# A change to a kernel

A Trainium2 kernel in Tile. Each change is traced through the code before it is run; then its result is given, and at the end why.

## The inputs

From the reference program:

~~~python
D_MODEL = 1024
BATCH = 1
SEQ = 512
DEPTH = 2
D_FF = 2816
MLSTM_HEADS = 4
MLSTM_HEAD_DIM = 64
MLSTM_WIDTH = MLSTM_HEADS * MLSTM_HEAD_DIM
MLSTM_CHUNK = 64
SSM_HEADS = 8
SSM_HEAD_DIM = 64
SSM_WIDTH = SSM_HEADS * SSM_HEAD_DIM
SSM_STATE = 128
SSM_GROUPS = 2
SSM_CONV = 4
SSM_CONV_DIM = SSM_WIDTH + 2 * SSM_GROUPS * SSM_STATE
SSM_CHUNK = 128
DIFF_HEADS = 4
DIFF_QK_DIM = 32
DIFF_V_DIM = 64
DIFF_WIDTH = DIFF_HEADS * DIFF_V_DIM
Q_BLOCK = 128
REL_BUCKETS = 32
REL_MAX_DIST = 128
D_MIX = MLSTM_WIDTH + SSM_WIDTH + DIFF_WIDTH
IN_SPLIT_SIZES = (MLSTM_WIDTH, MLSTM_WIDTH, MLSTM_WIDTH, MLSTM_WIDTH, MLSTM_HEADS, MLSTM_HEADS,
                  SSM_WIDTH, SSM_CONV_DIM, SSM_HEADS,
                  2 * DIFF_HEADS * DIFF_QK_DIM, 2 * DIFF_HEADS * DIFF_QK_DIM, DIFF_WIDTH)
D_IN = sum(IN_SPLIT_SIZES)
NORM_EPS = 1e-6
kernel_name = 'hymba_style_mlstm_ssd_diffattn_macaron'
~~~

The reference program's inputs, by name, type and shape:

~~~text
x: float32 [1, 512, 1024]
ffn1_norm_w: float32 [2, 1024]
ffn1_w_gate: float32 [2, 1024, 2816]
ffn1_w_up: float32 [2, 1024, 2816]
ffn1_w_down: float32 [2, 2816, 1024]
mix_norm_w: float32 [2, 1024]
w_in: float32 [2, 1024, 3344]
mlstm_gate_bias: float32 [2, 2, 4]
mlstm_norm_w: float32 [2, 256]
ssm_conv_w: float32 [2, 4, 1024]
ssm_conv_b: float32 [2, 1024]
ssm_dt_bias: float32 [2, 8]
ssm_A_log: float32 [2, 8]
ssm_D: float32 [2, 8]
ssm_norm_w: float32 [2, 512]
diff_q_norm_w: float32 [2, 2, 32]
diff_k_norm_w: float32 [2, 2, 32]
diff_lambda: float32 [2, 4, 32]
diff_subln_w: float32 [2, 64]
rel_bias: float32 [32, 4]
w_out: float32 [2, 1024, 1024]
ffn2_norm_w: float32 [2, 1024]
ffn2_w_gate: float32 [2, 1024, 2816]
ffn2_w_up: float32 [2, 1024, 2816]
ffn2_w_down: float32 [2, 2816, 1024]
~~~

## The kernel

This version passes the check below.

~~~python
import math
from contextlib import ExitStack, nullcontext
import numpy as np
import concourse.bass as bass
import concourse.tile as tile
from concourse import mybir
from concourse._compat import with_exitstack
F32 = mybir.dt.float32
F32R = mybir.dt.float32r
I32 = mybir.dt.int32
AF = mybir.ActivationFunctionType
ALU = mybir.AluOpType
AX = mybir.AxisListType
PSUM = bass.MemoryType.PSUM
DRAM = bass.MemoryType.DRAM
P = 128
S = 512
NB = S // P
DM = 1024
KD = DM // P
DFF = 2816
KF = DFF // P
DEPTH = 2
EPS = 1e-6
NEG = -1.0e30
NREL = 640
NBIG = 3
CB, RX, HB = 2, 6, 5
WHEN = ((3, 4, 6, 7, 9, 10, 12, 13), (3, 5, 7, 9, 11, 13, 15, 17))
PV_N1, PV_NM, PV_N2, PV_YW, PV_CW, PV_CB, PV_Q, PV_K, PV_N = 0, 8, 16, 24, 32, 64, 72, 73, 74
BC_GB, BC_AL, BC_D, BC_LAM, BC_N = 0, 16, 24, 32, 160
WIN_Q = KD * 272
WIN_Z, WIN_V, WIN_O = WIN_Q + 4096, WIN_Q + 8192, WIN_Q + 10240
CN_ID, CN_TRI, CN_SUF, CN_MSK, CN_N = 0, 128, 256, 384, 512
@with_exitstack
def hybrid_kernel(ctx, tc, aps, phases):
    nc = tc.nc
    pe, act, dve, pool = nc.tensor, nc.scalar, nc.vector, nc.gpsimd
    const = ctx.enter_context(tc.tile_pool(name="const", bufs=1))
    res = ctx.enter_context(tc.tile_pool(name="res", bufs=1))
    hand = ctx.enter_context(tc.tile_pool(name="hand", bufs=1))
    wp = ctx.enter_context(tc.tile_pool(name="wp", bufs=1))
    tp = ctx.enter_context(tc.tile_pool(name="tp", bufs=1))
    acc_pool = ctx.enter_context(tc.tile_pool(name="accp", bufs=3, space=PSUM))
    aux_pool = ctx.enter_context(tc.tile_pool(name="auxp", bufs=3, space=PSUM))
    sum_pool = ctx.enter_context(tc.tile_pool(name="sump", bufs=1, space=PSUM))
    side_pool = ctx.enter_context(tc.tile_pool(name="sidep", bufs=1, space=PSUM))
    dram = ctx.enter_context(tc.tile_pool(name="dram", bufs=1, space=DRAM))
    def acc():
        return acc_pool.tile([P, S], F32, name="acc", tag="acc")
    def aux():
        return aux_pool.tile([P, S], F32, name="aux", tag="aux")
    def side():
        return side_pool.tile([P, S], F32, name="side", tag="side")
    def total():
        return sum_pool.tile([P, S], F32, name="po", tag="po")
    x = [res.tile([P, S], F32, name=f"x{d}") for d in range(KD)]
    sqacc = res.tile([P, S], F32, name="sqacc")
    rsb = res.tile([P, S], F32, name="rsb")
    def handed(n, shape, dtype, name):
        return hand.tile(shape, dtype, name=name, tag=f"a{n}")
    parts = {}
    pv = const.tile([P, DEPTH * PV_N], F32, name="pv")
    cn = const.tile([P, CN_N], F32, name="cn")
    bc = const.tile([P, DEPTH * BC_N], F32, name="bc")
    ident = cn[:, CN_ID:CN_ID + P]
    tri = cn[:, CN_TRI:CN_TRI + P]
    suf = cn[:, CN_SUF:CN_SUF + P]
    ones = const.tile([P, P], F32, name="ones")
    dve.memset(ones, 1.0)
    WPC = 1024
    def load(src, soon=True):
        n = src.shape[1]
        with tc.high_priority() if soon else nullcontext():
            raw = wp.tile([P, WPC], F32, name="raw", tag="raw", bufs=4)
            nc.sync.dma_start(out=raw[:, :n], in_=src)
        return raw
    def split(raw, lo, n, eng=dve):
        with tc.high_priority():
            hi = wp.tile([P, WPC], F32R, name="whi", tag="whi", bufs=3)
            lw = wp.tile([P, WPC], F32R, name="wlo", tag="wlo", bufs=3)
            act.copy(hi[:, :n], raw[:, lo:lo + n])
            eng.tensor_tensor(lw[:, :n], raw[:, lo:lo + n], hi[:, :n].bitcast(F32), ALU.subtract)
        return hi, lw
    def mm3(out, lh, ll, rh, rl, first, last, skip=False):
        pe.matmul(out, lh, rh, start=first, stop=False, skip_group_check=skip)
        pe.matmul(out, lh, rl, start=False, stop=False, skip_group_check=skip)
        pe.matmul(out, ll, rh, start=False, stop=last, skip_group_check=skip)
    def square(d, tmp):
        if d == 0:
            act.activation(sqacc, x[d], AF.Square)
        else:
            sq = tmp()
            act.activation(sq, x[d], AF.Square)
            dve.tensor_tensor(sqacc, sqacc, sq, ALU.add)
    def prep(d, wcol, tmp):
        w = pv[:, wcol + d:wcol + d + 1]
        if d == 0:
            parts["xh"], parts["xl"] = [], []
        if d % 4 == 0:
            h4 = handed(d // 4, [P, 4, S], F32R, "xh4")
            l4 = handed(2 + d // 4, [P, 4, S], F32R, "xl4")
            parts["xh"] += [h4[:, n] for n in range(4)]
            parts["xl"] += [l4[:, n] for n in range(4)]
        xh, xl = parts["xh"][d], parts["xl"][d]
        act.activation(xh, x[d], AF.Copy, scale=w)
        dve.scalar_tensor_tensor(xl, x[d], w, xh.bitcast(F32), ALU.mult, ALU.subtract)
        square(d, tmp)
    def rstd(ssq, n, vq=None, src=None):
        shape = list(ssq.shape)
        w = 1
        for m in shape[1:]:
            w *= m
        v, q = vq or (tp.tile(shape, F32, name="rs_v", tag="rs_v%d" % w), tp.tile(shape, F32, name="rs_q", tag="rs_q%d" % w))
        dve.tensor_scalar(v, ssq if src is None else src, 1.0 / n, EPS, ALU.mult, ALU.add)
        dve.tensor_scalar(ssq.bitcast(I32), v.bitcast(I32), -0.5, float(0x5F3759DF), ALU.mult, ALU.add)
        for _ in range(3):
            dve.tensor_tensor(q, ssq, ssq, ALU.mult)
            dve.scalar_tensor_tensor(q, q, -0.5, v, ALU.mult, ALU.mult)
            dve.scalar_tensor_tensor(ssq, q, 1.5, ssq, ALU.add, ALU.mult)
    def rms_of_x():
        ps = aux()
        for j in range(NB):
            pe.matmul(ps[:, j:j + 1], sqacc[:, j * P:(j + 1) * P], ones[:, 0:1], start=True, stop=True)
        rst = tp.tile([P, NB], F32, name="rst", tag="rst", bufs=2)
        dve.tensor_copy(rst, ps[:, 0:NB])
        rstd(rst, DM)
        return rst
    def spread(rst):
        pb = aux()
        for j in range(NB):
            pe.matmul(pb[:, j * P:(j + 1) * P], rst[:, j:j + 1].broadcast_to([P, P]), ident, start=True, stop=True)
        act.copy(rsb, pb)
    STEPS = (("11", 0, "X"), ("s1", 3, "Y"), ("s2", 4, "X"), ("s4", 2, "Y"), ("s3", 5, "X"), ("12", 1, "Z"), ("22", 6, "X"))
    def ffn(l, which, nxt, first, ctx3):
        wcol = l * PV_N + (PV_N2 if which else PV_N1)
        fp = ctx3.enter_context(tc.tile_pool(name=f"f{l}{which}", bufs=1, reuse_waits="tile"))
        def cbig(name):
            return fp.tile([P, 2, 4, 256], F32, name=name, tag="c", bufs=CB)
        def tmp():
            return fp.tile([P, S], F32, name="sq", tag="sq", bufs=2)
        def loadx(src, soon=True):
            with tc.high_priority() if soon else nullcontext():
                raw = fp.tile([P, WPC], F32, name="rx", tag="rx", bufs=RX)
                nc.sync.dma_start(out=raw, in_=src)
            return raw
        def blocks_of(p):
            w = aps["wgu"][l, which, p]
            soon = not first or p > 1
            r = {"11": loadx(w[0], soon), "s1": loadx(w[2], soon)}
            with tc.high_priority() if soon else nullcontext():
                pool.dma_start(out=r["s1"], in_=w[3], accum_op=ALU.add)
            r["21"] = loadx(w[2], soon)
            r["s4"] = loadx(w[1], soon)
            r["12"] = load(w[1], soon)
            r["22"] = load(w[3], soon)
            return r
        raws0 = {}
        if first:
            with tc.high_priority():
                nc.sync.dma_start(out=pv, in_=aps["pv"])
                for n in range(2):
                    raws0[n] = load(aps["wgu"][l, which, 0, n])
                    for d in range(n, KD, 2):
                        nc.sync.dma_start(out=x[d], in_=aps["xT"][:, d, :])
                nc.sync.dma_start(out=cn, in_=aps["cn"])
                nc.sync.dma_start(out=bc, in_=aps["bc"])
            for d in range(KD):
                prep(d, wcol, tmp)
        xh, xl = parts["xh"], parts["xl"]
        xT = [handed(4 + n, [P, 4, 2, 256], F32R, f"xT{n}") for n in range(3)]
        neg = fp.tile([P, KD], F32, name="neg")
        dve.tensor_scalar(neg, pv[:, wcol:wcol + KD], -1.0, None, ALU.mult)
        t4 = fp.tile([P, 4, 256], F32, name="t4", tag="hh", bufs=HB)
        left, right = slice(0, 256), slice(256, 512)
        hF = {}
        def x_of(f, k):
            if 3 <= f < 6:
                return xT[f - 3][:, k, 0], xT[f - 3][:, k, 1]
            d, t = ((2 * k, left), (2 * k + 1, left), (2 * k + 1, right), None, None, None, (2 * k, right))[f]
            return xh[d][:, t], xl[d][:, t]
        def sums(n):
            for i in range(4):
                a, b = x[2 * i], x[2 * i + 1]
                w0, w1 = pv[:, wcol + 2 * i:wcol + 2 * i + 1], pv[:, wcol + 2 * i + 1:wcol + 2 * i + 2]
                n0, n1 = neg[:, 2 * i:2 * i + 1], neg[:, 2 * i + 1:2 * i + 2]
                if n == 0:
                    d0 = fp.tile([P, 2, 256], F32, name="d0", tag="sn", bufs=4)[:, 0]
                    dve.tensor_tensor(d0, a[:, right], a[:, left], ALU.subtract)
                    act.activation(t4[:, i], d0, AF.Copy, scale=w0)
                    v = t4[:, i]
                elif n == 1:
                    dve.scalar_tensor_tensor(t4[:, i], b[:, right], n1, t4[:, i], ALU.mult, ALU.add)
                    v = t4[:, i]
                else:
                    v = fp.tile([P, 2, 256], F32, name="t3", tag="sn", bufs=4)[:, 0]
                    act.activation(v, b[:, right], AF.Copy, scale=w1)
                    dve.scalar_tensor_tensor(v, a[:, right], n0, v, ALU.mult, ALU.add)
                hi, lo = xT[n][:, i, 0], xT[n][:, i, 1]
                act.copy(hi, v)
                dve.tensor_tensor(lo, v, hi.bitcast(F32), ALU.subtract)
        def last_sum():
            for i in range(4):
                w1 = pv[:, wcol + 2 * i + 1:wcol + 2 * i + 2]
                dve.scalar_tensor_tensor(t4[:, i], x[2 * i + 1][:, left], w1, t4[:, i], ALU.mult, ALU.add)
                hi, lo = x_of(6, i)
                act.copy(hi, t4[:, i])
                dve.tensor_tensor(lo, t4[:, i], hi.bitcast(F32), ALU.subtract)
        def rms():
            ps = side()
            tc.keep_in_program_order(pe.matmul(ps, ones, sqacc, start=True, stop=True))
            rstd(rsb, DM, (tmp(), tmp()), ps)
        def gate_up0(after):
            w = aps["wgu"][l, which, 0]
            c = cbig("c")
            ps = {}
            for n in range(4):
                m, par = divmod(n, 2)
                raw = raws0[n] if n in raws0 else load(w[n], not first)
                hi, lw = split(raw, 0, 1024)
                for s in range(2):
                    if par == 0:
                        ps[s, m] = aux() if m else acc()
                    for k in range(4):
                        cc = slice(s * 512 + k * P, s * 512 + (k + 1) * P)
                        d = 2 * k + par
                        mm3(ps[s, m], hi[:, cc], lw[:, cc], xh[d], xl[d], d == 0, d == KD - 1)
                after(n)
                if par == 1:
                    for s in range(2):
                        dve.tensor_tensor(c[:, s, 2 * m:2 * m + 2].rearrange("p a b -> p (a b)"), ps[s, m], rsb, ALU.mult)
            silu_gate(0, c)
        def gate_up(p, after):
            raws = blocks_of(p)
            c = cbig("c")
            ps, copies = {}, {}
            for n, (name, f, where) in enumerate(STEPS):
                if name in ("s2", "s3"):
                    a, b = (raws["11"], raws["s1"]) if name == "s2" else (raws["11"], raws["21"])
                    with tc.high_priority():
                        raws[name] = fp.tile([P, WPC], F32, name=name, tag="S", bufs=2)
                        dve.tensor_tensor(raws[name], a, b, ALU.subtract)
                        if name == "s2":
                            pool.dma_start(out=raws["s4"], in_=raws["s2"], accum_op=ALU.add)
                hi, lw = split(raws[name], 0, 1024)
                if name in ("11", "s1", "s2"):
                    copies[name] = fp.tile([P, 2, 256], F32, name="sn", tag="sn", bufs=4)
                for s in range(2):
                    new = (s, where) not in ps
                    if new:
                        ps[s, where] = (total() if s and p % 2 else acc()) if where == "X" else aux()
                    out = ps[s, where][:, 0:256]
                    for k in range(4):
                        cc = slice(s * 512 + k * P, s * 512 + (k + 1) * P)
                        mm3(out, hi[:, cc], lw[:, cc], *x_of(f, k), new and k == 0, k == 3, True)
                    if name in copies:
                        act.copy(copies[name][:, s], out)
                    elif name == "s4":
                        dve.tensor_tensor(c[:, s, 1], out, copies["s2"][:, s], ALU.add)
                    elif name == "s3":
                        act.copy(c[:, s, 3], out)
                    elif name == "12":
                        dve.tensor_tensor(c[:, s, 0], out, copies["11"][:, s], ALU.add)
                    else:
                        act.copy(c[:, s, 2], out)
                if name == "s3":
                    dve.tensor_tensor(c[:, :, 3], c[:, :, 3], copies["s1"], ALU.add)
                after(n)
            rb = rsb.rearrange("p (a b) -> p a b", b=256)[:, None].broadcast_to([P, 2, 2, 256])
            g, u = c[:, 0], c[:, 1]
            for t in (g, u):
                tv = t.rearrange("p (m n) t -> p m n t", m=2)
                dve.tensor_tensor(tv, tv, rb, ALU.mult)
            silu_gate(p, c)
        def silu_gate(p, c):
            g, u = c[:, 0], c[:, 1]
            act.activation(g, g, AF.Silu)
            dve.scalar_tensor_tensor(u, g, 0.5, u, ALU.mult, ALU.mult)
            hh = fp.tile([P, 4, 256], F32R, name="hh", tag="hh", bufs=HB)
            hl = fp.tile([P, 4, 256], F32R, name="hl", tag="hl", bufs=HB)
            act.copy(hh, u)
            dve.tensor_tensor(hl, u, hh.bitcast(F32), ALU.subtract)
            hF[p] = [(hh[:, 2 * n:2 * n + 2].rearrange("p a b -> p (a b)"),
                      hl[:, 2 * n:2 * n + 2].rearrange("p a b -> p (a b)")) for n in range(2)]
        def down(c, d, ps):
            fs = range(6 * c, min(6 * c + 6, KF))
            n = len(fs) * P
            raw = load(aps["wd3"][l, which, c, d] if c < 3 else aps["wd2"][l, which, d])
            hi, lw = split(raw, 0, n)
            for i, f in enumerate(fs):
                cc = slice(i * P, (i + 1) * P)
                mm3(ps, hi[:, cc], lw[:, cc], *hF[f // 2][f % 2], i == 0, i == len(fs) - 1)
            dve.tensor_tensor(x[d], ps, x[d], ALU.add)
            if c == 3:
                if nxt is None:
                    nc.sync.dma_start(out=aps["out"][:, d, :], in_=x[d])
                else:
                    prep(d, nxt[1], tmp)
        todo, bias = [], []
        for p in range(KF // 2):
            when = WHEN[p < 9]
            base = 7 * (p % 3)
            def after(n):
                if p == 0:
                    if n == 0:
                        rms()
                    if n < 3:
                        sums(n)
                    if first and n == 3:
                        bias.append(load_bias(lambda tag: fp.tile([P, WPC], F32, name="b" + tag, tag=tag, bufs=HB)))
                    return
                if p == 1 and n == 0:
                    last_sum()
                if first and p == 2 and n == 3:
                    build_bias(*bias[0])
                if first and p in (5, 6, 7, 8) and n == 1:
                    spread_bias(p - 5)
                for _ in range(when.count(base + n)):
                    if todo:
                        down(*todo.pop(0), side())
            gate_up(p, after) if p else gate_up0(after)
            if p % 3 == 2:
                todo += [(p // 3, d) for d in range(KD)]
        while todo:
            down(*todo.pop(0), side())
        for d in range(KD):
            down(3, d, aux() if d % 2 else acc())
    bias_dram = dram.tile([4, P, NREL], F32, name="bias_dram")
    row_dram = dram.tile([DEPTH, 12, S], F32, name="row_dram")
    qk_dram = dram.tile([2, 2, 2, 4, 32, S], F32, name="qk_dram")
    brow_dram = dram.tile([4, NREL], F32, name="brow_dram")
    def load_bias(big):
        oh = big("hh")[0:33, 0:NREL]
        nc.sync.dma_start(out=oh, in_=aps["oh"])
        rb = tp.tile([33, 4], F32, name="rb")
        dve.memset(rb, NEG)
        nc.sync.dma_start(out=rb[0:32], in_=aps["rel_bias"])
        dve.tensor_scalar(rb, rb, -1.0, None, ALU.mult)
        return oh, rb, big("hl")[0:4, 0:NREL]
    def build_bias(oh, rb, row):
        for a, b in ((0, 320), (320, 640)):
            ps = side()
            pe.matmul(ps[0:4, :b - a], rb, oh[:, a:b], start=True, stop=True)
            dve.tensor_copy(row[:, a:b], ps[0:4, :b - a])
        pool.dma_start(out=brow_dram, in_=row)
    def spread_bias(h):
        pool.dma_start(out=bias_dram[h], in_=brow_dram[h:h + 1].broadcast_to([P, NREL]))
    def mixer(l, nxt, ctx2):
        pvl, bcl = l * PV_N, l * BC_N
        mp = ctx2.enter_context(tc.tile_pool(name=f"mx{l}", bufs=1, reuse_waits="tile"))
        xh, xl = parts["xh"], parts["xl"]
        slots = {}
        for first, names in (
            (8, "dv0 dv1 Yd0 Yd1 xs0 xs1 BT0 BT1 CT0 CT1 st0 st1 xd0 xd1 zs0 zs1 zs2 zs3"),
            (0, "mq0 mk0 mq1 mk1 og0 og1 Ym0 Ym1 yh6 yl6"),
            (12, "xs2 xs3 yl2 yl3 yl4 yl5 st2 _ xd2"),
            (12, "yh7 yl7"),
            (22, "hl0 hl1 hl2 hl3"),
            (14, "hl4 hl5 hl6 hl7"),
            (22, "yh0 yl0 yh1 yl1"),
        ):
            for n, name in enumerate(names.split()):
                slots[name] = first + n
        late = {}
        def t2(name):
            n = slots[name]
            if n >= 8:
                return mp.tile([P, S], F32, name=name, tag=f"s{n}")
            tag = "stk" if n >= 4 else "stq"
            if tag not in late:
                late[tag] = t8("late", tag)
            return late[tag][:, n % 4]
        def t8(name, tag):
            at = {"y8": 4, "stq": 5, "stk": 6}.get(tag)
            if at is not None:
                return handed(at, [P, NB, S], F32, name)
            return mp.tile([P, NB, S], F32, name=name, tag=tag)
        def tmp(name, tag, bufs=2):
            return mp.tile([P, S], F32, name=name, tag=tag, bufs=bufs)
        def tmp0():
            return tmp("sq", "t0")
        def big(name):
            return mp.tile([P, 1280], F32, name=name, tag="big", bufs=NBIG)
        def pair(name):
            t = [t2(name + "0"), t2(name + "1")]
            return t, [t[j // 2][:, (j % 2) * 256:(j % 2) * 256 + 256] for j in range(NB)]
        def msplit(raw, lo, n):
            return split(raw, lo, n)
        def token_proj(first, n, mid=None):
            per = 512 // n
            ps = [side() if j == 3 else acc() for j in range(NB // per)]
            out = [ps[j // per][:, (j % per) * n:(j % per) * n + n] for j in range(NB)]
            pk = 4 if n == 256 else 2
            for r in range(0, KD, pk):
                raw = load(aps["win"][l][:, first + r * n:first + (r + pk) * n])
                hi, lw = msplit(raw, 0, pk * n)
                for kk in range(pk):
                    k = r + kk
                    if k == 4 and mid:
                        mid()
                    c = slice(kk * n, (kk + 1) * n)
                    for j in range(NB):
                        t = slice(j * P, (j + 1) * P)
                        mm3(out[j], xh[k][:, t], xl[k][:, t], hi[:, c], lw[:, c],
                            k == 0 and j % per == 0, k == KD - 1 and j % per == per - 1)
            return out
        def feat_proj(i):
            c, r = divmod(i, 2)
            hi, lw = msplit(load(aps["winf"][l, c][:, r * 1024:(r + 1) * 1024]), 0, 1024)
            ps = acc()
            for k in range(KD):
                cc = slice(k * P, (k + 1) * P)
                mm3(ps, hi[:, cc], lw[:, cc], xh[k], xl[k], k == 0, k == KD - 1)
            return ps
        def blocks(ap, n):
            return ap.rearrange("p (j n) -> p j n", n=n)
        rms = {}
        pg = token_proj(0, 272, lambda: rms.update(t=rms_of_x()))
        rst = rms["t"]
        spread(rst)
        rsh = mp.tile([P, NB], F32, name="rsh")
        dve.tensor_scalar(rsh, rst, 0.5, None, ALU.mult)
        _, dv = pair("dv")
        G0 = mp.tile([P, NB, 16], F32, name="G0")
        for j in range(NB):
            act.activation(dv[j], pg[j][:, 0:256], AF.Copy, scale=rst[:, j:j + 1])
            dve.tensor_scalar(G0[:, j, :], pg[j][:, 256:272], rst[:, j:j + 1], None, ALU.mult)
        lv = bc[:, bcl + BC_LAM:bcl + BC_LAM + 128].rearrange("p (a b n) -> p a b n", a=2, b=2)
        lp = mp.tile([P, 2, 32], F32, name="lp")
        dve.tensor_tensor(lp, lv[:, :, 0, :], lv[:, :, 1, :], ALU.mult)
        lam = mp.tile([P, 2], F32, name="lam")
        dve.tensor_reduce(lam, lp, AX.X, ALU.add)
        act.activation(lam, lam, AF.Exp)
        lam_init = 0.8 - 0.6 * math.exp(-0.3 * l)
        dve.scalar_tensor_tensor(lam[:, 0:1], lam[:, 0:1], lam_init, lam[:, 1:2], ALU.add, ALU.subtract)
        lam = lam[:, 0:1]
        yw = mp.tile([P, KD], F32, name="yw")
        dve.tensor_scalar(yw[:, 0:2], pv[:, pvl + PV_YW:pvl + PV_YW + 2], 0.5, None, ALU.mult)
        dve.tensor_copy(yw[:, 2:6], pv[:, pvl + PV_YW + 2:pvl + PV_YW + 6])
        dve.tensor_scalar(yw[:, 6:8], pv[:, pvl + PV_YW + 6:pvl + PV_YW + 8], 1.0 - lam_init, None, ALU.mult)
        qw = mp.tile([P, 1], F32, name="qw")
        dve.tensor_scalar(qw, pv[:, pvl + PV_Q:pvl + PV_Q + 1], -(32.0 ** -0.5), None, ALU.mult)
        kw = pv[:, pvl + PV_K:pvl + PV_K + 1]
        qk = t8("qk", "q8")
        ssq = mp.tile([P, NB, 16], F32, name="ssq")
        for n in range(2):
            pq = token_proj(WIN_Q + 2048 * n, 256)
            for j in range(NB):
                act.activation(qk[:, j, n * 256:(n + 1) * 256], pq[j], AF.Copy, scale=rst[:, j:j + 1])
        for j in range(NB):
            sq = tmp("qsq", "t0")
            act.activation(sq, qk[:, j], AF.Square)
            dve.tensor_reduce(ssq[:, j], blocks(sq, 32), AX.X, ALU.add)
        rstd(ssq, 32)
        for j in range(NB):
            v = blocks(qk[:, j], 32)
            dve.tensor_tensor(v, v, ssq[:, j, :, None].broadcast_to([P, 16, 32]), ALU.mult)
        for i in (0, 2, 1, 3):
            pt = aux()
            for j in range(NB):
                pe.transpose(pt[:, j * P:(j + 1) * P], qk[:, j, i * P:(i + 1) * P], ident)
            w = qw if i < 2 else kw
            hi = t2(f"hl{i}").bitcast(F32R)
            lo = t2(f"hl{4 + i}").bitcast(F32R)
            act.activation(hi, pt, AF.Copy, scale=w)
            dve.scalar_tensor_tensor(lo, pt, w, hi.bitcast(F32), ALU.mult, ALU.subtract)
            for n, part in enumerate((hi, lo)):
                pool.dma_start(out=qk_dram[i // 2, i % 2, n].rearrange("u p c -> (u p) c"), in_=part.bitcast(F32))
        gb = bc[:, bcl + BC_GB:bcl + BC_GB + 16]
        dve.tensor_tensor(G0, G0, gb[:, None, :].broadcast_to([P, NB, 16]), ALU.add)
        zz = G0[:, :, 4:16]
        sh = [P, NB, 12]
        u = mp.tile(sh, F32, name="g_u")
        s2 = mp.tile(sh, F32, name="g_s2")
        ho = mp.tile(sh, F32, name="g_ho")
        act.activation(u, zz, AF.Abs)
        act.activation(u, u, AF.Exp, scale=-1.0)
        dve.tensor_scalar(s2, u, 2.0, None, ALU.add)
        dve.reciprocal(s2, s2)
        dve.tensor_tensor(u, u, s2, ALU.mult)
        dve.tensor_tensor(s2, u, u, ALU.mult)
        dve.tensor_scalar(ho, s2, 1.0 / 15.0, None, ALU.mult)
        for c in (13.0, 11.0, 9.0, 7.0, 5.0, 3.0):
            dve.scalar_tensor_tensor(ho, ho, 1.0 / c, s2, ALU.add, ALU.mult)
        dve.scalar_tensor_tensor(ho, ho, 1.0, u, ALU.add, ALU.mult)
        lfa = mp.tile(sh, F32, name="lfa")
        dt = mp.tile([P, NB, 8], F32, name="dt")
        mn = mp.tile([P, NB, 4], F32, name="g_mn")
        dve.tensor_scalar(mn, G0[:, :, 4:8], 0.0, None, ALU.min)
        dve.scalar_tensor_tensor(lfa[:, :, 0:4], ho[:, :, 0:4], -2.0, mn, ALU.mult, ALU.add)
        dve.tensor_scalar(dt, G0[:, :, 8:16], 0.0, None, ALU.max)
        dve.scalar_tensor_tensor(dt, ho[:, :, 4:12], 2.0, dt, ALU.mult, ALU.add)
        ea8 = mp.tile([P, 8], F32, name="ea8")
        act.activation(ea8, bc[:, bcl + BC_AL:bcl + BC_AL + 8], AF.Exp)
        dve.scalar_tensor_tensor(lfa[:, :, 4:12], dt, -1.0, ea8[:, None, :].broadcast_to([P, NB, 8]), ALU.mult, ALU.mult)
        pc = aux()
        pcv = pc[:, 0:144].rearrange("p (a j n) -> p a j n", a=3, n=12)
        pe.matmul(pcv[:, 0], tri, lfa, start=True, stop=True)
        pe.matmul(pcv[:, 1], suf, lfa, start=True, stop=True)
        pe.matmul(pcv[:, 2], ones, lfa, start=True, stop=True)
        cs = mp.tile([P, 3, NB, 12], F32, name="cs")
        dve.tensor_copy(cs, pcv)
        cum, after, tot = cs[:, 0], cs[:, 1], cs[:, 2]
        pa = aux()
        for j in range(NB):
            pe.transpose(pa[0:8, j * P:(j + 1) * P], cum[:, j, 4:12], ident)
        ar = tmp("ar", "t1")[0:8]
        act.mul(ar, pa[0:8], -1.0)
        pool.dma_start(out=row_dram[l, 4:12], in_=ar)
        nacs = mp.tile([P, NB, 8], F32, name="nacs")
        dve.tensor_scalar(nacs, cum[:, :, 4:12], -1.0, None, ALU.mult)
        eacs = mp.tile([P, NB, 8], F32, name="eacs")
        act.activation(eacs, cum[:, :, 4:12], AF.Exp)
        din = mp.tile([P, NB, 8], F32, name="din")
        dve.tensor_tensor(din, tot[:, :, 4:12], cum[:, :, 4:12], ALU.subtract)
        act.activation(din, din, AF.Exp)
        cdec = mp.tile([P, NB, 8], F32, name="cdec")
        act.activation(cdec, tot[:, :, 4:12], AF.Exp)
        G = mp.tile([P, NB * NB, 4], F32, name="Gm")
        pool.memset(G, 0.0)
        ig = G0[:, :, 0:4]
        dve.tensor_tensor(G[:, 0:16:5], ig, cum[:, :, 0:4], ALU.subtract)
        dve.tensor_tensor(G[:, 1:12:5], ig[:, 0:3], after[:, 0:3, 0:4], ALU.add)
        dve.tensor_tensor(G[:, 2:8:5], G[:, 1:7:5], tot[:, 1:3, 0:4], ALU.add)
        dve.tensor_tensor(G[:, 3:4], G[:, 2:3], tot[:, 2:3, 0:4], ALU.add)
        Ps = mp.tile([P, NB, 4], F32, name="Ps")
        pool.memset(Ps[:, 0], 0.0)
        dve.tensor_copy(Ps[:, 1], tot[:, 0, 0:4])
        dve.tensor_tensor(Ps[:, 2], Ps[:, 1], tot[:, 1, 0:4], ALU.add)
        dve.tensor_tensor(Ps[:, 3], Ps[:, 2], tot[:, 2, 0:4], ALU.add)
        pr = aux()
        for j in range(NB):
            pe.transpose(pr[0:16, j * P:(j + 1) * P], G[:, 4 * j:4 * j + 4, :].rearrange("p a b -> p (a b)"), ident)
        pr2 = aux()
        pe.transpose(pr2[0:16, 0:P], Ps.rearrange("p a b -> p (a b)"), ident)
        ps0 = mp.tile([16, 1], F32, name="ps0")
        dve.tensor_copy(ps0, pr2[0:16, 0:1])
        gr = tmp("gr", "tb", 4)[0:16]
        act.copy(gr, pr[0:16, :])
        mr = tmp("mr", "tb", 4)[0:16]
        dve.tensor_tensor_scan(mr, gr, gr, ps0, ALU.max, ALU.max)
        for b in range(NB):
            pool.dma_start(out=row_dram[l, 0:4, b * P:(b + 1) * P], in_=mr[4 * b:4 * b + 4, b * P:(b + 1) * P])
        pm = aux()
        pmv = pm[:, 0:64].rearrange("p (a n) -> p a n", n=4)
        for j in range(NB):
            pe.transpose(pm[:, j * 16:(j + 1) * 16], mr[:, j * P:(j + 1) * P], ident[0:16, 0:16])
        em = mp.tile([P, NB, 4], F32, name="em")
        dve.tensor_tensor(em, pmv[:, 0:16:5], cum[:, :, 0:4], ALU.add)
        act.activation(em, em, AF.Exp, scale=-1.0)
        Yd2, Yd = pair("Yd")
        steps = [(p, i, h) for p in range(2) for i in range(NB) for h in range(2)]
        at = {}
        def load_pair(p):
            st_ = []
            for n, parts in enumerate(((0, 0, 1), (0, 1, 0))):
                t = t8("st", "stk" if n else "stq")
                for r, part in enumerate(parts):
                    pool.dma_start(out=t[32 * r:32 * r + 32], in_=qk_dram[n, p, part].rearrange("u p c -> p u c"))
                st_.append(t[0:96].bitcast(F32R))
            T = big("T")
            for r in range(2):
                src = bass.AP(tensor=bias_dram.tensor, offset=bias_dram.offset + (2 * p + r) * P * NREL + 127,
                              ap=[[NREL - 1, P], [1, S]])
                pool.dma_start(out=T[:, r * S:(r + 1) * S], in_=src)
            at["st"], at["T"] = st_, T
        def soft(n):
            p, i, h = steps[n]
            w = (i + 1) * P
            if i == 0 and h == 0:
                load_pair(p)
            if h == 0:
                at["sm", p, i] = mp.tile([P, 2, 2], F32, name="sm", tag="sm", bufs=4)
            sm = at["sm", p, i]
            pr_ = []
            for m in range(2):
                lg = aux()
                pe.matmul(lg[:, :w], at["st"][0][:, 2 * h + m, i * P:(i + 1) * P], at["st"][1][:, 2 * h + m, 0:w],
                          start=True, stop=True)
                L = tmp("L", "t0")
                mx = mp.tile([P, 1], F32, name="mx", tag="mx", bufs=4)
                dve.tensor_tensor_reduce(out=L[:, :w], in0=lg[:, :w], in1=at["T"][:, h * S + S - w:h * S + S],
                                         scale=1.0, scalar=3.0e38, op0=ALU.add, op1=ALU.min, accum_out=mx)
                pt = tmp("pt", "tb", 4)
                act.activation(pt[:, :w], L[:, :w], AF.Exp, bias=mx, scale=-1.0, accum_out=sm[:, m, h:h + 1])
                pr_.append(pt)
            ka = mp.tile([P, 1], F32, name="ka", tag="ka", bufs=4)
            dve.reciprocal(ka, sm[:, 1, h:h + 1])
            dve.scalar_tensor_tensor(ka, sm[:, 0, h:h + 1], lam, ka, ALU.mult, ALU.mult)
            dve.scalar_tensor_tensor(pr_[0][:, :w], pr_[1][:, :w], ka, pr_[0][:, :w], ALU.mult, ALU.subtract)
            at["p", n] = pr_[0]
        def turn(n):
            i = steps[n][1]
            w = (i + 1) * P
            pat = aux()
            for j in range(i + 1):
                pe.transpose(pat[:, j * P:(j + 1) * P], at["p", n][:, j * P:(j + 1) * P], ident)
            aT = tmp("aT", "t1")
            act.copy(aT[:, :w], pat[:, :w])
            at["a", n] = aT
        def weigh(n):
            p, i, h = steps[n]
            if i == 0 and h == 0:
                at["po"] = total()
            po = at["po"][:, i * P:(i + 1) * P]
            for j in range(i + 1):
                pe.matmul(po[:, h * 64:(h + 1) * 64], at["a", n][:, j * P:(j + 1) * P],
                          dv[j][:, (2 * p + h) * 64:(2 * p + h + 1) * 64], start=j == 0, stop=j == i)
            if h == 1:
                sm = at["sm", p, i]
                dve.reciprocal(sm[:, 0], sm[:, 0])
                dve.scalar_tensor_tensor(blocks(Yd[i][:, p * P:(p + 1) * P], 64), blocks(po, 64), -1.0,
                                         sm[:, 0, :, None].broadcast_to([P, 2, 64]), ALU.mult, ALU.mult)
        for n in range(len(steps) + 2):
            if n >= 2:
                weigh(n - 2)
            if n < len(steps):
                soft(n)
            if 1 <= n <= len(steps):
                turn(n - 1)
        cwh = mp.tile([P, 40], F32, name="cwh")
        dve.tensor_scalar(cwh, pv[:, pvl + PV_CW:pvl + PV_CW + 40], 0.5, None, ALU.mult)
        def conv(i, name):
            ps = feat_proj(4 + i)
            rw = mp.tile([P, 3 + S], F32, name="rw", tag="rw", bufs=2)
            dve.memset(rw[:, 0:3], 0.0)
            dve.tensor_tensor(rw[:, 3:3 + S], ps, rsb, ALU.mult)
            t = t2(name)
            cw = 4 * i
            act.activation(t, rw[:, 3:3 + S], AF.Identity, scale=cwh[:, cw + 3:cw + 4], bias=cwh[:, 32 + i:33 + i])
            for k in range(3):
                dve.scalar_tensor_tensor(t, rw[:, k:k + S], cwh[:, cw + k:cw + k + 1], t, ALU.mult, ALU.add)
            th = rw[:, 0:S]
            act.activation(th, t, AF.Tanh)
            dve.scalar_tensor_tensor(t, th, 1.0, t, ALU.add, ALU.mult)
            return t
        mask8 = cn[:, None, CN_MSK:CN_MSK + P].broadcast_to([P, 2 * NB, P])
        def over_heads(ap):
            return ap[:, :, None].broadcast_to([P, 8, 64])
        YS = t8("YS", "y8")
        XC = t8("XC", "q8")
        dsk = bc[:, bcl + BC_D:bcl + BC_D + 8]
        def conv_x(i):
            t = conv(i, f"xs{i}")
            pt = side()
            for j in range(NB):
                pe.transpose(pt[:, j * P:(j + 1) * P], t[:, j * P:(j + 1) * P], ident)
            hs = slice(2 * i, 2 * i + 2)
            sh4 = [P, NB, 2, 64]
            def view(ap):
                return ap[:, :, i * P:(i + 1) * P].rearrange("p j (h n) -> p j h n", n=64)
            pv4 = pt.rearrange("p (j h n) -> p j h n", j=NB, n=64)
            dve.tensor_tensor(view(XC), pv4, dt[:, :, hs, None].broadcast_to(sh4), ALU.mult)
            dve.tensor_tensor(view(YS), pv4, dsk[:, None, hs, None].broadcast_to(sh4), ALU.mult)
        for i in range(4):
            conv_x(i)
        BT = [conv(4 + g, f"BT{g}") for g in range(2)]
        CT = [conv(6 + g, f"CT{g}") for g in range(2)]
        for g in range(2):
            pG = (side if g else total)()
            for j in range(NB):
                b = slice(j * P, (j + 1) * P)
                pe.matmul(pG[:, b], BT[g][:, b], CT[g][:, b], start=True, stop=True)
            for pr_i in (2 * g, 2 * g + 1):
                sS = big("sS")
                both = sS[:, 0:2 * S]
                src = row_dram[l, 4 + 2 * pr_i:6 + 2 * pr_i, :].rearrange("(a h) n -> a h n", a=1)
                nc.sync.dma_start(out=blocks(both, P), in_=mask8)
                pool.dma_start(out=both.rearrange("p (h n) -> p h n", n=S), in_=src.broadcast_to([P, 2, S]),
                               accum_op=ALU.add)
                for hh in range(2):
                    D = sS[:, hh * S:(hh + 1) * S]
                    for j in range(NB):
                        b = slice(j * P, (j + 1) * P)
                        act.activation(D[:, b], D[:, b], AF.Exp, bias=nacs[:, j, 2 * pr_i + hh:2 * pr_i + hh + 1],
                                       scale=-1.0)
                    dve.tensor_tensor(D, pG, D, ALU.mult)
                py = aux()
                for j in range(NB):
                    for hh in range(2):
                        h = 2 * pr_i + hh
                        pe.matmul(py[:, j * P + hh * 64:j * P + hh * 64 + 64],
                                  sS[:, hh * S + j * P:hh * S + (j + 1) * P], XC[:, j, h * 64:(h + 1) * 64],
                                  start=True, stop=True)
                v = YS[:, :, pr_i * P:(pr_i + 1) * P]
                dve.tensor_tensor(v, v, blocks(py, P), ALU.add)
        st = None
        for j in range(NB - 1):
            xd = t2(f"xd{j}")
            dve.tensor_tensor(blocks(xd, 64), blocks(XC[:, j], 64), over_heads(din[:, j]), ALU.mult)
            pt = aux()
            for g in range(2):
                pe.transpose(pt[:, g * P:(g + 1) * P], BT[g][:, j * P:(j + 1) * P], ident)
            bt = tmp("bt", "t1")
            act.copy(bt[:, 0:256], pt[:, 0:256])
            pst = aux()
            for g in range(2):
                pe.matmul(pst[:, g * 256:(g + 1) * 256], bt[:, g * P:(g + 1) * P], xd[:, g * 256:(g + 1) * 256],
                          start=True, stop=True)
            t = t2(f"st{j}")
            if j == 0:
                act.copy(t, pst)
            else:
                dve.tensor_tensor(blocks(t, 64), blocks(st, 64), over_heads(cdec[:, j]), ALU.mult)
                dve.tensor_tensor(t, t, pst, ALU.add)
            st = t
            b = slice((j + 1) * P, (j + 2) * P)
            pf = aux()
            for g in range(2):
                c = slice(g * 256, (g + 1) * 256)
                pe.matmul(pf[:, c], CT[g][:, b], st[:, c], start=True, stop=True)
            yo = tmp("yo", "tb", 4)
            dve.tensor_tensor(blocks(yo, 64), blocks(pf, 64), over_heads(eacs[:, j + 1]), ALU.mult)
            dve.tensor_tensor(YS[:, j + 1], YS[:, j + 1], yo, ALU.add)
        def head_norm(Y2, name):
            r = mp.tile([P, 16], F32, name=name, tag="hn", bufs=2)
            for a in range(2):
                q = tmp("hsq", "t0")
                act.activation(q, Y2[a], AF.Square)
                dve.tensor_reduce(r[:, a * 8:a * 8 + 8], blocks(q, 64), AX.X, ALU.add)
            rstd(r, 64)
            for a in range(2):
                v = blocks(Y2[a], 64)
                dve.tensor_tensor(v, v, r[:, a * 8:a * 8 + 8, None].broadcast_to([P, 8, 64]), ALU.mult)
        yh, yl = [None] * KD, [None] * KD
        def transpose_out(k, src, hi=None):
            pt = aux()
            for j in range(NB):
                pe.transpose(pt[:, j * P:(j + 1) * P], src(j), ident)
            hi = t2(f"yh{k}") if hi is None else hi
            lo = t2(f"yl{k}")
            act.activation(hi.bitcast(F32R), pt, AF.Copy, scale=yw[:, k:k + 1])
            dve.scalar_tensor_tensor(lo.bitcast(F32R), pt, yw[:, k:k + 1], hi, ALU.mult, ALU.subtract)
            yh[k], yl[k] = hi.bitcast(F32R), lo.bitcast(F32R)
        head_norm(Yd2, "ndif")
        for k in (6, 7):
            transpose_out(k, lambda j: Yd[j][:, (k - 6) * P:(k - 5) * P])
        ysq = mp.tile([P, NB, 2], F32, name="ysq")
        zs = [t2(f"zs{j}") for j in range(NB)]
        for n in range(2):
            pz = token_proj(WIN_Z + 2048 * n, 256)
            for j in range(NB):
                z = zs[j][:, n * 256:(n + 1) * 256]
                zt = mp.tile([P, 3 + S], F32, name="zt", tag="rw", bufs=2)[:, 0:256]
                act.activation(zt, pz[j], AF.Tanh, scale=rsh[:, j:j + 1])
                act.activation(z, pz[j], AF.Copy, scale=rsh[:, j:j + 1])
                dve.scalar_tensor_tensor(z, zt, 1.0, z, ALU.add, ALU.mult)
        for j in range(NB):
            dve.tensor_tensor(YS[:, j], YS[:, j], zs[j], ALU.mult)
            for g in range(2):
                sq = tmp("ysqt", "t0")
                act.activation(sq[:, 0:256], YS[:, j, g * 256:(g + 1) * 256], AF.Square, accum_out=ysq[:, j, g:g + 1])
        rstd(ysq, 256)
        for j in range(NB):
            for g in range(2):
                c = slice(g * 256, (g + 1) * 256)
                dve.tensor_scalar(YS[:, j, c], YS[:, j, c], ysq[:, j, g:g + 1], None, ALU.mult)
        y8 = t8("yh2", "q8")
        for k in (2, 3, 4, 5):
            transpose_out(k, lambda j: YS[:, j, (k - 2) * P:(k - 1) * P], y8[:, k - 2])
        off = (512, 896, 1152)
        def at_(j, n):
            c = j * P if n == j else off[j] + (n - j - 1) * P
            return slice(c, c + P)
        Ym2, Ym = pair("Ym")
        wD = [None] * 4
        def decay(h):
            mb = mp.tile([P, S], F32, name="row", tag="row", bufs=2)
            nc.sync.dma_start(out=mb, in_=row_dram[l, h:h + 1, :].broadcast_to([P, S]))
            D = big("D")
            nc.sync.dma_start(out=blocks(D[:, 0:S], P), in_=cn[:, None, CN_MSK:CN_MSK + P].broadcast_to([P, NB, P]))
            pool.dma_start(out=D[:, 0:S], in_=row_dram[l, h:h + 1, :].broadcast_to([P, S]), accum_op=ALU.add)
            for j in range(NB):
                for n in range(j, NB):
                    act.activation(D[:, at_(j, n)], D[:, at_(j, n)] if n == j else mb[:, n * P:(n + 1) * P],
                                   AF.Exp, bias=G[:, 4 * j + n, h:h + 1], scale=-1.0)
            wD[h] = D
        def scores(h):
            hp = slice((h % 2) * 64, (h % 2) * 64 + 64)
            D = wD[h]
            for j in range(NB):
                n = (NB - j) * P
                sp = (total, side)[j % 2]()
                pe.matmul(sp[:, :n], mk[h // 2][hp, j * P:(j + 1) * P], mq[h // 2][hp, j * P:S], start=True, stop=True)
                dve.tensor_tensor(D[:, at_(j, j)], sp[:, :P], D[:, at_(j, j)], ALU.mult)
                if n > P:
                    t = slice(off[j], off[j] + n - P)
                    dve.tensor_tensor(D[:, t], sp[:, P:n], D[:, t], ALU.mult)
        def value(h):
            D = wD[h]
            pn = aux()
            pnv = pn[:, 0:260].rearrange("p (a n) -> p a n", n=65)
            for n in range(NB):
                for j in range(n + 1):
                    pe.matmul(pnv[:, n, :], D[:, at_(j, n)], V[:, j, h, :],
                              start=j == 0, stop=j == n)
            dn = mp.tile([P, NB], F32, name="dn", tag="dn", bufs=2)
            act.activation(dn, pnv[:, :, 64], AF.Abs)
            dve.tensor_tensor(dn, dn, em[:, :, h], ALU.max)
            dve.reciprocal(dn, dn)
            for a in range(2):
                c = slice(2 * a, 2 * a + 2)
                dve.tensor_tensor(blocks(Ym2[a], 256)[:, :, h * 64:(h + 1) * 64], pnv[:, c, 0:64],
                                  dn[:, c, None].broadcast_to([P, 2, 64]), ALU.mult)
        mq, mk = [], []
        decay(0)
        decay(1)
        for i in range(2):
            ps = feat_proj(2 * i)
            t = t2(f"mq{i}")
            dve.tensor_tensor(t, ps, rsb, ALU.mult)
            mq.append(t)
            ps = feat_proj(2 * i + 1)
            t = t2(f"mk{i}")
            dve.scalar_tensor_tensor(t, ps, 64.0 ** -0.5, rsb, ALU.mult, ALU.mult)
            mk.append(t)
        scores(0)
        scores(1)
        pv_ = token_proj(WIN_V, 256)
        V = mp.tile([P, NB, 4, 65], F32, name="V")
        for j in range(NB):
            pool.memset(V[:, j, :, 64:65], 1.0)
            act.activation(V[:, j, :, 0:64], blocks(pv_[j], 64), AF.Copy, scale=rst[:, j:j + 1])
        value(0)
        decay(2)
        scores(2)
        value(1)
        decay(3)
        scores(3)
        value(2)
        value(3)
        po_ = token_proj(WIN_O, 256)
        og2, og = pair("og")
        for j in range(NB):
            act.activation(og[j], po_[j], AF.Tanh, scale=rsh[:, j:j + 1])
        order = (6, 7, 2, 3, 4, 5, 0, 1)
        wo = {}
        def w_out(d, ns):
            if d not in wo:
                raw = load(aps["wout"][l, d // 2][:, d % 2 * 1024:(d % 2 + 1) * 1024])
                wo[d] = split(raw, 0, 1024) + (aux() if d % 2 else acc(),)
            hi, lw, ps = wo[d]
            for n in ns:
                k = order[n]
                cc = slice(k * P, (k + 1) * P)
                mm3(ps, hi[:, cc], lw[:, cc], yh[k], yl[k], n == 0, n == KD - 1)
            if n == KD - 1:
                dve.tensor_tensor(x[d], ps, x[d], ALU.add)
                if nxt is None:
                    nc.sync.dma_start(out=aps["out"][:, d, :], in_=x[d])
                else:
                    prep(d, nxt[1], tmp0)
        for d in range(2):
            w_out(d, range(6))
        head_norm(Ym2, "nml")
        for a in range(2):
            dve.scalar_tensor_tensor(Ym2[a], og2[a], 1.0, Ym2[a], ALU.add, ALU.mult)
        for k in (0, 1):
            transpose_out(k, lambda j: Ym[j][:, k * P:(k + 1) * P])
        for d in range(2):
            w_out(d, range(6, 8))
        for d in range(2, KD):
            w_out(d, range(8))
    wcols = {"f1": PV_N1, "mx": PV_NM, "f2": PV_N2}
    for n, (kind, l) in enumerate(phases):
        nxt = None
        if n + 1 < len(phases):
            nxt = phases[n + 1][0], phases[n + 1][1] * PV_N + wcols[phases[n + 1][0]]
        with ExitStack() as ctx2:
            if kind == "mx":
                mixer(l, nxt, ctx2)
            else:
                ffn(l, 0 if kind == "f1" else 1, nxt, n == 0, ctx2)
PHASES = [(kind, l) for l in range(DEPTH) for kind in ("f1", "mx", "f2")]
def _bucket_rows():
    rel = 511 - np.arange(NREL)
    n = np.maximum(rel, 0)
    nf = np.maximum(n, 1).astype(np.float32)
    large = 16 + (np.log(nf / np.float32(16)) / np.float32(math.log(128 / 16)) * np.float32(16)).astype(np.int32)
    b = np.where(n < 16, n, np.minimum(large, 31))
    oh = np.zeros((33, NREL), np.float32)
    for u in range(NREL):
        oh[b[u] if rel[u] >= 0 else 32, u] = 1.0
    return oh
def _constants():
    cn = np.zeros((P, CN_N), np.float32)
    i = np.arange(P)
    cn[:, CN_ID:CN_ID + P] = np.eye(P)
    cn[:, CN_TRI:CN_TRI + P] = i[:, None] <= i[None, :]
    cn[:, CN_SUF:CN_SUF + P] = i[:, None] > i[None, :]
    cn[:, CN_MSK:CN_MSK + P] = np.where(i[:, None] <= i[None, :], 0.0, -NEG)
    return cn
def layout(inp):
    a = {k: np.asarray(v) for k, v in inp.items()}
    L = DEPTH
    f = np.ascontiguousarray
    out = {}
    out["xT"] = f(a["x"][0].T.reshape(KD, P, S).transpose(1, 0, 2))
    def cols(w, n):
        k = w.shape[1] // P
        return w.reshape(L, k, P, n, P).transpose(0, 3, 2, 1, 4)
    def pairs(w, n):
        k = w.shape[1] // P
        c = cols(w, n).reshape(L, n // 2, 2, P, k // 2, 2, P)
        return c.transpose(0, 1, 2, 5, 3, 4, 6).reshape(L, n // 2, 4, P, k // 2, P)
    gu = np.stack([np.stack([pairs(a[f"ffn{i}_w_{n}"], KF) for n in ("gate", "up")], axis=4) for i in (1, 2)], axis=1)
    out["wgu"] = f(gu.reshape(L, 2, KF // 2, 4, P, 1024))
    dn = np.stack([cols(a[f"ffn{i}_w_down"], KD) for i in (1, 2)], axis=1)
    d3 = dn[:, :, :, :, :18].reshape(L, 2, KD, P, 3, 768).transpose(0, 1, 4, 2, 3, 5)
    out["wd3"] = f(d3)
    out["wd2"] = f(dn[:, :, :, :, 18:].reshape(L, 2, KD, P, 512))
    wo = cols(a["w_out"], KD)
    out["wout"] = f(wo.reshape(L, 4, 2, P, 1024).transpose(0, 1, 3, 2, 4).reshape(L, 4, P, 2048))
    wi = a["w_in"]
    o = dict(mq=0, mk=256, mv=512, mo=768, mi=1024, mf=1028, z=1032, xs=1544, B=2056, C=2312, dt=2568,
             dq=2576, dk=2832, dv=3088)
    def sl(n, w):
        return wi[:, :, o[n]:o[n] + w]
    groups = [[sl("dv", 256), sl("mi", 4), sl("mf", 4), sl("dt", 8)], [sl("dq", 256)], [sl("dk", 256)],
              [sl("z", 512)[..., :256]], [sl("z", 512)[..., 256:]], [sl("mv", 256)], [sl("mo", 256)]]
    win = [np.concatenate(g, axis=2).reshape(L, KD, P, -1).transpose(0, 2, 1, 3).reshape(L, P, -1) for g in groups]
    win = f(np.concatenate(win, axis=2))
    out["win"] = win
    q, k = sl("mq", 256), sl("mk", 256)
    wf = np.concatenate([q[..., :128], k[..., :128], q[..., 128:], k[..., 128:], sl("xs", 512), sl("B", 256), sl("C", 256)], axis=2)
    wf = cols(wf, 12).reshape(L, 6, 2, P, 1024).transpose(0, 1, 3, 2, 4)
    out["winf"] = f(wf.reshape(L, 6, P, 2048))
    pv = np.zeros((P, L, PV_N), np.float32)
    bc = np.zeros((L, BC_N), np.float32)
    for l in range(L):
        pv[:, l, PV_N1:PV_N1 + 8] = a["ffn1_norm_w"][l].reshape(8, P).T
        pv[:, l, PV_NM:PV_NM + 8] = a["mix_norm_w"][l].reshape(8, P).T
        pv[:, l, PV_N2:PV_N2 + 8] = a["ffn2_norm_w"][l].reshape(8, P).T
        yw = np.concatenate([a["mlstm_norm_w"][l], a["ssm_norm_w"][l]] + [a["diff_subln_w"][l]] * 4)
        pv[:, l, PV_YW:PV_YW + 8] = yw.reshape(8, P).T
        pv[:, l, PV_CW:PV_CW + 32] = a["ssm_conv_w"][l].reshape(4, 8, P).transpose(2, 1, 0).reshape(P, 32)
        pv[:, l, PV_CB:PV_CB + 8] = a["ssm_conv_b"][l].reshape(8, P).T
        pv[:, l, PV_Q] = np.concatenate([a["diff_q_norm_w"][l].reshape(64)] * 2)
        pv[:, l, PV_K] = np.concatenate([a["diff_k_norm_w"][l].reshape(64)] * 2)
        bc[l, BC_GB:BC_GB + 8] = a["mlstm_gate_bias"][l].reshape(8)
        bc[l, BC_GB + 8:BC_GB + 16] = a["ssm_dt_bias"][l]
        bc[l, BC_AL:BC_AL + 8] = a["ssm_A_log"][l]
        bc[l, BC_D:BC_D + 8] = a["ssm_D"][l]
        bc[l, BC_LAM:BC_LAM + 128] = a["diff_lambda"][l].reshape(128)
    out["pv"] = f(pv.reshape(P, L * PV_N))
    out["bc"] = f(np.broadcast_to(bc.reshape(1, L * BC_N), (P, L * BC_N)))
    out["cn"] = _constants()
    out["oh"] = _bucket_rows()
    out["rel_bias"] = f(a["rel_bias"])
    return out
def kernel(**inputs):
    import concourse.bacc as bacc
    from concourse.bass_utils import run_bass_kernel_spmd
    arrays = layout(inputs)
    nc = bacc.Bacc("TRN2", target_bir_lowering=False, num_devices=1, dynamic_dma_scratch_size=2048)
    aps = {}
    for name, v in arrays.items():
        aps[name] = nc.dram_tensor(name, v.shape, mybir.dt.from_np(v.dtype), kind="ExternalInput").ap()
    aps["out"] = nc.dram_tensor("out", (P, KD, S), F32, kind="ExternalOutput").ap()
    with tile.TileContext(nc) as tc:
        hybrid_kernel(tc, aps, PHASES)
    r = run_bass_kernel_spmd(nc, [arrays], core_ids=[0])
    y = r.results[0]["out"]
    return np.ascontiguousarray(y.transpose(2, 1, 0).reshape(1, S, DM))
~~~

## The check

Each version is built for the chip and then run in the instruction-level simulator with its race detector on. The run must end, and the outputs must be finite and agree with the reference within bounds. A version can fail by a data race, a semaphore race, a deadlock, NaN or inf, wrong values, a read of memory that it has not written, or a refusal by the build. The simulator fills memory that was never written with NaN and refuses most reads of bytes that still belong to an earlier tile. Tile gives a tile its slot at its first write; tiles of one tag take their slots in the order in which the code first writes them, while other ready work may be reordered; a deadlock over slots is found when the kernel is built.

## Change 1, to the kernel above

~~~diff
--- before.py
+++ after.py
@@ -106,13 +106,13 @@
         act.activation(xh, x[d], AF.Copy, scale=w)
         dve.scalar_tensor_tensor(xl, x[d], w, xh.bitcast(F32), ALU.mult, ALU.subtract)
         square(d, tmp)
-    def rstd(ssq, n, vq=None, src=None):
+    def rstd(ssq, n):
         shape = list(ssq.shape)
         w = 1
         for m in shape[1:]:
             w *= m
-        v, q = vq or (tp.tile(shape, F32, name="rs_v", tag="rs_v%d" % w), tp.tile(shape, F32, name="rs_q", tag="rs_q%d" % w))
-        dve.tensor_scalar(v, ssq if src is None else src, 1.0 / n, EPS, ALU.mult, ALU.add)
+        v, q = (tp.tile(shape, F32, name="rs_v", tag="rs_v%d" % w), tp.tile(shape, F32, name="rs_q", tag="rs_q%d" % w))
+        dve.tensor_scalar(v, ssq, 1.0 / n, EPS, ALU.mult, ALU.add)
         dve.tensor_scalar(ssq.bitcast(I32), v.bitcast(I32), -0.5, float(0x5F3759DF), ALU.mult, ALU.add)
         for _ in range(3):
             dve.tensor_tensor(q, ssq, ssq, ALU.mult)
@@ -206,17 +206,14 @@
                 hi, lo = x_of(6, i)
                 act.copy(hi, t4[:, i])
                 dve.tensor_tensor(lo, t4[:, i], hi.bitcast(F32), ALU.subtract)
-        def rms():
-            ps = side()
-            tc.keep_in_program_order(pe.matmul(ps, ones, sqacc, start=True, stop=True))
-            rstd(rsb, DM, (tmp(), tmp()), ps)
+        rst = {}
         def gate_up0(after):
             w = aps["wgu"][l, which, 0]
             c = cbig("c")
             ps = {}
             for n in range(4):
                 m, par = divmod(n, 2)
-                raw = raws0[n] if n in raws0 else load(w[n], not first)
+                raw = raws0[n] if n in raws0 else (load if n < 2 else loadx)(w[n], not first)
                 hi, lw = split(raw, 0, 1024)
                 for s in range(2):
                     if par == 0:
@@ -303,7 +300,10 @@
             def after(n):
                 if p == 0:
                     if n == 0:
-                        rms()
+                        with tc.high_priority():
+                            rst["t"] = rms_of_x()
+                    if n == 2:
+                        spread(rst["t"])
                     if n < 3:
                         sums(n)
                     if first and n == 3:
~~~

### Trace

1. The hunks, in order.
 - `rstd(ssq, n)`: loses `vq` and `src`; `v`, `q` now always come from `tp` tags `rs_v%d` and `rs_q%d`, and the input is `ssq` itself.
 - `rms()` in `ffn` is removed: one `side()` PSUM tile, two `sq` tiles, the ones-matmul with its program-order pin, and the Newton steps written straight into `rsb`. A dict `rst = {}` takes its place.
 - In `gate_up0`, raw weights for n >= 2 come from `loadx` (tag `rx`, `RX` = 6 slots) instead of `load` (tag `raw`, 4 slots).
 - In `after`, p == 0: at n == 0 `rms_of_x()` runs under high priority (an `aux` bank, tile `rst`); at n == 2 `spread(rst["t"])` runs (an `aux` bank, then a write of `rsb`).

2. `rstd` callers. After the change the calls are `rstd(rst, DM)`, `rstd(ssq, 32)`, `rstd(r, 64)` and `rstd(ysq, 256)`. None passes a third argument, and the only caller that did was the removed `rms()`. In `rms_of_x`, `rst` is [128, 4], so w = 4 and the tags are `rs_v4` and `rs_q4`. The mixer already makes these through the same function. `v` is written before its read, `q` is written in the loop, and `ssq` is read by the first `tensor_scalar` before its int view is overwritten. This hunk closes.

3. `loadx` for n = 2, 3. `out["wgu"]` has last dimensions (4, 128, 1024), so `w[n]` is [128, 1024], which matches `out=raw` with `WPC` = 1024. `split(raw, 0, 1024)` reads exactly the columns written. `loadx` accepts `(src, soon)`. Slot count: p = 0 takes two `rx` slots, and p = 1 takes four more (`11`, `s1`, `21`, `s4`), six in all. The p = 2 tiles reuse slots whose last readers are the p = 0 splits, which need nothing from p = 2. No cycle arises.
 Space: tag `rx` existed with six slots, and no tag grows. When `first` is true, `raws0` covers n = 0 and 1 only, so n = 2 and 3 go to `loadx` with `soon` false. That is a legal call.

4. PSUM slots in `gate_up0`, three `aux` slots. n = 0 makes two `acc` tiles (s = 0, 1; m = 0). `after(0)` makes one `aux` for the statistics, freed by `dve.tensor_copy(rst, ps[:, 0:NB])`. n = 2 makes two `aux` tiles (m = 1) that stay live until the n = 3 multiply. `after(2)` makes a third for `spread`, freed by `act.copy(rsb, pb)`. That slot is free once `rst` has been copied, and this copy depends only on `sqacc` and the four one-column matmuls. Is there a deadlock? The spread matmuls need `rst` and `ident`, both produced without the m = 1 groups, so there is none.

5. Engine rules for the moved statistics. Each of the four `pe.matmul(ps[:, j:j + 1], sqacc[...], ones[:, 0:1], start=True, stop=True)` is a complete one-shot group in its own column. The Trainium skill's page on PSUM says `first_mm` clears the accumulation bits of the bank and not its data, so columns 0 to 2 survive the later ones. `sqacc` is complete: `prep` for d = 0..7 precedes `gate_up0` in the code, in the first phase directly and in later ones at the end of the previous phase. `spread` writes 4 x 128 = 512 fp32 columns, one bank. It reads `ident` from `cn`, whose load is issued in the `first` branch. These operands are legal.

6. Who writes `rsb`, and before which read? After the change the only writer in `ffn` is `act.copy(rsb, pb)` inside `spread`, called from `after(2)`. The readers in `gate_up0` are:
 `if par == 1: for s in range(2): dve.tensor_tensor(c[...], ps[s, m], rsb, ALU.mult)`.
 Running the loop by hand with `m, par = divmod(n, 2)`:
 - n = 0: m = 0, par = 0; matmuls into `ps[0,0]` and `ps[1,0]`; `after(0)` gives `rst["t"]` and `sums(0)`. No read of `rsb`.
 - n = 1: m = 0, par = 1; matmuls close both groups at d = 7; `after(1)` runs `sums(1)` only. Then the multiply reads `rsb` for s = 0 and s = 1.
 - n = 2: m = 1, par = 0; `after(2)` runs `spread`, the first write of `rsb`.
 - n = 3: m = 1, par = 1; the multiply reads `rsb`, now valid.
 So the n = 1 reads come ahead of the write in program order.

7. Could anything else have filled `rsb` by then? In phase 0 (`f1`, layer 0) `rsb = res.tile(...)` is only declared. No memset, DMA or copy touches it before `gate_up0`; the first branch loads `pv`, `x`, `cn`, `bc` and weights. The removed `rstd(rsb, DM, ...)` at n = 0 was its earliest writer, and it preceded the n = 1 multiply.

8. Could the scheduler move `spread` ahead of those reads? Dependencies are recorded in the order the code issues accesses. The read at n = 1 precedes the write at n = 2, so the recorded relation is write-after-read, which holds the copy behind the two multiplies. The high-priority block covers `rms_of_x` only, and priority does not turn a later write into the producer of an earlier read. Tile also gives `rsb` its slot at the first write, so the n = 1 reads name a tile that owns no bytes yet.

9. Later phases, briefly. In phase 2 (`f2`, layer 0) the n = 1 multiply would read the `rsb` left by the mixer's `spread`, computed from the older `x`, which would give finite but wrong scaling for gate and up block m = 0. This comes after the phase 0 fault.

10. Remaining places. Dropping `keep_in_program_order` removes an ordering pin, but the data dependency on `sqacc` and the slot order of `aux` remain. `rst` as a dict is filled at n = 0 before its use at n = 2. `gate_up(p)` for p >= 1 reads `rsb` after the write and is sound.

11. Weighing. The read of `rsb` at n = 1 in the first FFN is certain on every schedule, since no writer exists ahead of it. Stale scaling in later phases ranks below it, and NaN in the output would only be its consequence if the read were let through. The forecast is a failure through a read of memory that was never written.

Verdict before the run: it reads memory that it has not written, or goes out of bounds (chance of passing: 2 in 100).

### Result

The version read memory that it had not written, or went out of bounds.

~~~text
RuntimeError: Attempt to read data for sbuf tensor rsb_93 (id: 15) accessed memory that's uninitialized
~~~

## Trying a fix

Step 6 found this fault. The message's `rsb_93` (id 15) is the SBUF tile `rsb`, read by the `par == 1` multiplies at n = 1, while `spread` first writes it at n = 2. The repair can put that write before the n = 1 multiplies, in `after(1)`.

~~~diff
--- before.py
+++ after.py
@@ -303,5 +303,5 @@
                         with tc.high_priority():
                             rst["t"] = rms_of_x()
-                    if n == 2:
+                    if n == 1:
                         spread(rst["t"])
                     if n < 3:
~~~

`after(n)` runs before the `par == 1` multiplies, so `spread` at n = 1 writes all 512 columns of `rsb` ahead of the first read, in every phase. Its `rst` comes from n = 0. The statistics and `spread` take one `aux` slot each of three, and the two m = 1 tiles follow after both can drain. The remaining risk is a scheduling or slot fault hidden behind the first, for the program-order pin is gone. That risk looks small. Chance of passing: 90 in 100.

The patched version passed the check.

The pass confirms that writing `rsb` in `after(1)`, ahead of the n = 1 multiplies, cures the fault, in the later FFN phases too. The patch keeps every hunk and gives up only the n = 2 place of `spread`, an iteration of slack behind the statistics. No hunk was tested alone, and the patched version was not run on a chip. The code shows no other fault to mend.

## Why change 1 failed

The check's rule decides the case: memory may not be read before it has been written. Before the change these multiplies were protected by `rms()`, which wrote `rsb` in `after(0)`.

A chip would be harmed by the code's own order (not run): gate and up columns of m = 0 would be scaled by leftover SBUF bytes in the first phase, and by an earlier phase's scale afterwards.

The trace in hindsight. Steps 6 and 7 decided it and hold. One clause of step 3 is false: of the four `rx` tiles of p = 2, only two can take the slots of p = 0. With six slots the other two take slots of p = 1, whose last readers also need nothing from p = 2, so its conclusion stands. The closing words of step 8, that the tile "owns no bytes yet", rest on the stated slot rule, and the message does not test them. The stale scale of step 9 was never reached by the failing run. The patched version keeps the `rstd` and `loadx` hunks, and its pass shows no failure in the simulator from the doubts closed in steps 2 to 5. It issues `spread` one iteration earlier than step 4 counted, and still four `aux` tiles pass through three slots.

To carry over. When a change replaces an early writer of a long-lived tile by one called later from a per-iteration hook, list every read of that tile by loop index. Compare each with the iteration in which the new write is issued, in the first phase above all.
